# A change to a kernel

A Trainium2 kernel in raw Bass. Each change is traced through the code before it is run; then its result is given, and at the end why.

## The inputs

From the reference program:

~~~python
D_MODEL = 1024
BATCH = 1
SEQ = 256
DEPTH = 2
CHUNK = 64
MEM_LEN = 256
Q_BLOCK = 128
N_MIXERS = 2
DA_HEADS = 6
DA_HEAD_DIM = 64
DA_WIDTH = DA_HEADS * 2 * DA_HEAD_DIM
HG_HEADS = 6
HG_KEY_DIM = 128
HG_VAL_DIM = 128
HG_KEY_WIDTH = HG_HEADS * HG_KEY_DIM
HG_VAL_WIDTH = HG_HEADS * HG_VAL_DIM
MEM_HEADS = 4
MEM_HEAD_DIM = 64
MEM_WIDTH = MEM_HEADS * MEM_HEAD_DIM
MIX_WIDTH = DA_WIDTH + MEM_WIDTH
D_FF_DENSE = 2816
N_EXPERTS = 8
TOP_K = 2
D_FF_EXPERT = 3584
EPS = 1e-6
MASK_VALUE = -1e30
N_A = (DEPTH + 1) // 2
N_B = DEPTH // 2
F32 = jnp.float32
RET_HEADS = 4
RET_DK = 256
RET_DV = 512
RET_CHUNK = 128
MLA_HEADS = 8
MLA_NOPE = 128
MLA_ROPE = 64
MLA_V = 128
MLA_Q_RANK = 256
MLA_KV_RANK = 256
ATTN_Q_BLOCK = 128
MOBA_HEADS = 16
MOBA_DH = D_MODEL // MOBA_HEADS
MOBA_BLOCK = 256
MOBA_TOPK = 3
MOBA_Q_CHUNK = 32
ROPE_THETA = 10000.0
LN_EPS = 1e-5
RMS_EPS = 1e-6
NEG = -1e30
DN_ALPHA = (2.0 * DEPTH) ** 0.25
DN_BETA = (8.0 * DEPTH) ** -0.25
N_ODD = DEPTH // 2
def setup_inputs(seed=0):
    out = dict(first_inputs(seed))
    for name, value in second_inputs(seed + 1).items():
        if name != "x":
            out[name + "_2"] = value
    for name, value in third_inputs(seed + 2).items():
        if name != "x":
            out[name + "_3"] = value
    return out
def setup_inputs(seed=0):
    import zlib
    import numpy as np
    out = dict(_drawn_inputs(seed))
    spreads = {}
    factors = {'a_mem_norm': 8.0,
     'b_out_norm': 3.324,
     'b_mem_norm': 8.0,
     'q_norm_even_2': 8.0,
     'kv_norm_even_2': 8.0,
     'norm_post_3': 2.958,
     'mlstm_conv_b_3': 2.692}
    for name, (base, spread) in spreads.items():
        noise = np.random.default_rng([zlib.crc32(name.encode()), seed]).standard_normal(out[name].shape)
        drawn = base * np.exp(spread * noise) if base else spread * noise
        out[name] = __import__('jax').numpy.asarray(drawn.astype(out[name].dtype))
    for name, factor in factors.items():
        out[name] = (out[name] * factor).astype(out[name].dtype)
    return out
~~~

## The kernel

This version passes the check below. Parts that the changes do not touch are left out, as marked.

~~~python
from contextlib import ExitStack, contextmanager
import numpy as np
import concourse.bass as bass
from concourse import mybir
F32 = mybir.dt.float32
F32R = mybir.dt.float32r
I32 = mybir.dt.int32
U32 = mybir.dt.uint32
ACT = mybir.ActivationFunctionType
ALU = mybir.AluOpType
AX_X = mybir.AxisListType.X
ds = bass.ds
P = 128
S = 256
TT = S // P
D = 1024
# ... lines 17 to 23 stand in the diff
def constant_arrays():
    t = np.arange(S)
    c = {}
    c["ident"] = np.eye(P)
    c["upper"] = np.triu(np.ones((P, P)))
    c["ones"] = np.ones((P, P))
    def token_major(m):
        return m.reshape(TT, P, -1).transpose(1, 0, 2)
    causal = np.where(t[None, :] <= t[:, None], 0.0, NEG)
    c["causal"] = token_major(causal)
    allowed = (t[None, :] // 64) <= (t[:, None] // 64)
    dist = np.abs(t[:, None] - t[None, :]).astype(np.float32)
    biases = [np.where(allowed, -np.float32(s) * dist, NEG) for s in alibi_slopes(6)]
    c["alibi"] = np.stack([np.concatenate([b[P:, :], b[:P, :P]], 1) for b in biases], 1)
    rel = (t[None, :] - t[:, None]).astype(np.float64)
    log_g = np.log(1.0 - 2.0 ** (-5.0 - np.arange(4)))
    c["decay"] = np.stack([token_major(np.where(rel >= 0, np.exp(g * np.maximum(rel, 0)) / 16.0, 0.0))
                           for g in log_g], 1)
    j, tt = np.arange(P)[:, None], np.arange(P)[None, :]
    sums, masks = [np.where(j > tt, 1.0, 0.0)], []
    for half in (64, 32, 16, 8, 4, 2, 1):
        mid = (tt // (2 * half)) * 2 * half + half
        sums.append(np.where(tt >= mid, (j >= mid) & (j <= tt), (j > tt) & (j < mid)))
        s_, t_ = np.arange(P)[:, None], np.arange(P)[None, :]
        masks.append((s_ // (2 * half) == t_ // (2 * half)) & (s_ % (2 * half) < half) & (t_ % (2 * half) >= half))
    sums.append(np.where(j <= tt, 1.0, 0.0))
    masks.append(np.eye(P))
    c["levels"] = np.stack(sums, 1)
    c["level_masks"] = np.stack(masks, 1)
    pair = np.zeros((P, P))
    for i in range(0, P, 2):
        pair[i, i + 1], pair[i + 1, i] = -1.0, 1.0
    half = np.zeros((P, P))
    for b in (0, 64):
        for i in range(32):
            half[b + i, b + 32 + i], half[b + 32 + i, b + i] = -1.0, 1.0
    c["pair_rot"], c["half_rot"] = pair.T, half.T
    lin = np.linspace(0.0, 1.0, P, dtype=np.float32)
    ret = (np.float32(1.0) / (np.float32(10000.0) ** lin)).astype(np.float32)
    ang = (np.float32(1.0) / np.float32(10000.0) ** (np.arange(0, 64, 2, dtype=np.float32) / np.float32(64))
           ).astype(np.float32)
    c["freq"] = np.stack([np.repeat(ret[:64], 2), np.repeat(ret[64:], 2), np.tile(ang, 4)], 1)
    n_cmp = S // 16 - 1
    end = np.arange(n_cmp) * 16 + 31
    c["cmp_mask"] = token_major(np.where(end[None, :] <= t[:, None], 0.0, NEG))
    c["experts"] = np.tile(np.arange(8.0), (P, 1))
    c["slots"] = np.tile(np.arange(float(S)), (P, 1))
    return {k: np.ascontiguousarray(v.reshape(v.shape[0], -1), dtype=np.float32) for k, v in c.items()}
def column_table():
    rows, at = [], {}
    def add(key, name, offset, n):
        at[key] = sum(r[2] for r in rows)
        rows.append((name, offset, n))
    for key, n in (("a_norm_mix", 8), ("a_mem_norm", 8), ("b_norm_mix", 8), ("b_mem_norm", 8), ("dense_norm", 8),
                   ("moe_norm", 8), ("a_subln", 1), ("b_out_norm", 1), ("q_norm_even_2", 2), ("kv_norm_even_2", 2),
                   ("norm_pre_3", 8), ("mlstm_norm_3", 8), ("conf_ln_g_3", 8), ("conf_ln_b_3", 8),
                   ("conf_dw_b_3", 8), ("mlstm_conv_b_3", 16)):
        add(key, key, 0, n)
    add("shift", "b_ada_3", 0, 8)
    add("scale", "b_ada_3", 1024, 8)
    add("gate", "b_ada_3", 2048, 8)
    for key, off, n in (("qk", 0, 16), ("ao", 3072, 8), ("az", 4096, 8), ("ba", 5128, 8), ("bb", 6152, 8),
                        ("bz", 7176, 8), ("cq", 8200, 8), ("ckc", 9224, 2), ("cvc", 9480, 2), ("cks", 9736, 2),
                        ("ckw", 10248, 2), ("cz", 10784, 8), ("mg", 11808, 24)):
        add(key, "b_in_3", off, n)
    add("conv", "mlstm_conv_w_3", 0, 64)
    add("pe", "nsa_cmp_pe_3", 0, 64)
    add("dw", "conf_dw_w_3", 0, 248)
    return rows, at
COLUMN_ROWS, COL = column_table()
N_COLS = sum(r[2] for r in COLUMN_ROWS)
class Fields:
    pass
class Order:
    def __init__(self, eng, sem):
        self.eng, self.sem, self.n = eng, sem, 0
    def __call__(self, instruction):
        instruction.then_inc(self.sem, 1)
# ... lines 102 to 111 stand in the diff
def stage(k, name):
# ... lines 113 to 123 stand in the diff
    def whole(p):
        def part(a, b):
            rows = w[(k0 + a) * P:(k0 + b) * P, :].rearrange("(k p) c -> p k c", p=P)
            cols = c0 + p * width
            return (lambda slot: slot[:, a * width:b * width].rearrange("p (k c) -> p k c", k=b - a),
                    rows[:, :, ds(cols, width)])
        return [part(0, half), part(half, nk)]
    r = Fields()
    r.source = source or (src if callable(src) else lambda p: src)
    r.kind, r.src, r.evict, r.on, r.count, r.width, r.nk = kind, src, evict, on, count, width, nk
    r.acc, r.n, r.tiles, r.rows, r.loads, r.bias = acc, n, tiles, rows, loads or whole, bias
    r.split = isinstance(src, tuple)
    r.parts = (2 if width >= 2 * P else 1) if r.split else 0
    r.per_turn = SLOTS
    w_ = width // max(r.parts, 1)
    grid = lambda slot: slot[:, 0:nk * width].rearrange("p (k c) -> p k c", k=nk)
    r.by_rows = r.split and kind == "T" and r.parts == 2
    if r.by_rows:
        r.part_view = lambda slot, p, h: grid(slot)[:, h * (nk // 2):(h + 1) * (nk // 2), :]
        r.part_shape = lambda p: (nk // 2, width)
    else:
        r.part_view = lambda slot, p, h: grid(slot)[:, :, h * w_:(h + 1) * w_]
        r.part_shape = lambda p: (nk, w_)
    r.pieces = pieces
    return r
def grouped_loads(w, nk, outer, inner, pick):
    def loads(p):
        out = []
        for kk in range(nk):
            rows = pick(w[kk * P:(kk + 1) * P, :], p)
            out.append((lambda slot, kk=kk: slot[:, kk * outer * inner:(kk + 1) * outer * inner]
                        .rearrange("p (g c) -> p g c", g=outer), rows))
        return out
    return loads
def nonzero(value):
    return not isinstance(value, int) or value > 0
class Stream:
    def __init__(self, k):
        self.k = k
        self.jobs = []
        self.starts = []
        self.flat = []
        self.groups = self.halves = self.pairs = 0
        self.at = 0
    def add(self, runs):
        self.jobs.append(runs)
        self.starts.append(len(self.flat))
        for r in runs:
            r.first, r.group, r.halves, r.pairs = len(self.flat), self.groups, self.halves, self.pairs
            self.flat += [(r, p) for p in range(r.count)]
            self.groups += r.count // r.acc if r.kind not in ("experts", "routed") else 0
            self.halves += r.count * r.parts
            self.pairs += r.count * (r.parts == 2)
    def place(self, r, i, j):
        m, per = Fields(), r.per_turn
        m.r, m.j, m.i = r, j, i
        m.p = i * per + j
        m.number = i * per + (r.first + j)
        m.slot = (r.first + j) % SLOTS
        m.uses = i * (per // SLOTS) + (r.first + j) // SLOTS
        group = r.group + j // r.acc
        m.bank, m.before = group % SLOTS, i + group // SLOTS
        m.halves = i * (per * r.parts) + (r.halves + j * r.parts)
        m.pairs = i * (per * (r.parts == 2)) + (r.pairs + j * (r.parts == 2))
        return m
    def load(self, sp, r, i, j):
        m = self.place(r, i, j)
        if nonzero(m.uses):
            sp.wait_ge(self.k.panel_used, m.number - (SLOTS - 1))
        for dst, src in (r.loads(m.p) if r.kind != "experts" else r.expert_loads(i + j // r.per_turn, j % r.per_turn)):
            sp.dma_start(dst(self.k.ring[:, m.slot, :]), src).then_inc(self.k.panel_loaded[m.slot], 16)
    def load_range(self, sp, a, b):
        while a < b:
            r, p = self.flat[a]
            n = min(r.count - p, b - a)
            trips = n // r.per_turn if n >= 2 * r.per_turn and a >= SLOTS else 0
            if trips:
                with sp.Fori(0, trips) as i:
# ... lines 202 to 366 left out
            def _(sp):
                for dst, src in extra:
                    sp.dma_start(dst, src).then_inc(extra_loaded, 16)
                self.ahead(sp)
                if extra:
                    sp.wait_ge(extra_loaded, 16 * len(extra))
            @st.block.tensor
            def _(pe):
                beside = steps.get("pe")
                if features:
                    for c in range(DC):
                        turn(c)
                for r in runs:
                    if not beside and not features:
                        self.each(pe, r, lambda m: self.products(pe, m))
                        continue
                    for p in range(r.count):
                        self.products(pe, self.place(r, 0, p), by_chunk=features and r is runs[0] and p == 0)
                        if not beside:
                            continue
                        for step in beside.get(r.first - runs[0].first + p + 2, ()):
                            step()
            @st.block.scalar
            def _(act):
                self.each_with_next(act, runs, lambda m, halves=(0, 1): self.round_weights(act, m, halves),
                                    lambda m: evict(act, m, "act"), steps.get("act", {}))
            @st.block.vector
            def _(dve):
                self.each_with_next(dve, runs, lambda m, halves=(0, 1): self.rest_of_weights(dve, m, halves),
                                    lambda m: evict(dve, m, "dve"), steps.get("dve", {}), evict_first=norm)
            if "pool" in steps:
                @st.block.gpsimd
                def _(pool):
                    for step in steps["pool"]:
                        step()
# ... lines 402 to 426 left out
    return k.cols[:, COL[key] + c:COL[key] + c + 1]
def features_of(k, st, banks, x, out, gain, shift=None):
    nc = k.nc
    turned, high_ready, split = st.sem("turned"), st.sem("high_ready"), st.sem("features_split")
    def chunk(c):
        return k.ps[:, banks[c // 2], (c % 2) * S:(c % 2 + 1) * S]
    def turn(c):
        for t in range(TT):
            last = nc.tensor.matmul(chunk(c)[:, t * P:(t + 1) * P], x[:, t, c * P:(c + 1) * P], k.diag[:, t, :],
                                    start=True, stop=True)
        last.then_inc(turned, 1)
    def high(c):
        nc.scalar.wait_ge(turned, 2 * (c // 2) + 2)
        nc.scalar.activation(out[0][:, c, :], chunk(c), ACT.Identity, scale=gain(c),
                             bias=shift(c) if shift else 0.0).then_inc(high_ready, 1)
    def low(c):
        nc.vector.wait_ge(high_ready, 2 * (c // 2) + 2)
        hi = out[0][:, c, :].bitcast(F32)
        nc.vector.scalar_tensor_tensor(out[1][:, c, :], chunk(c), gain(c), hi, ALU.mult,
                                       ALU.subtract).then_inc(split, 1)
    return turn, high, low, split
def scales_of(k, st, eps=1e-6):
    nc = k.nc
    squares_summed, half_ready, root_ready = st.sem("squares_summed"), st.sem("half_ready"), st.sem("root_ready")
    scale_ready = st.sem("scale_ready")
    def squares(half, x, junk):
        if half:
            nc.scalar.wait_ge(squares_summed, 1)
        for t in range(TT):
            last = nc.scalar.activation(junk(t), x[:, t, half * 512:(half + 1) * 512], ACT.Square,
                                        accum_out=k.stat[:, 2 * half + t:2 * half + t + 1])
        last.then_inc(squares_summed, 1)
    def first_half():
        nc.vector.wait_ge(squares_summed, 1)
        nc.vector.tensor_scalar(k.stat[:, 4:6], k.stat[:, 0:2], 1.0 / D, eps, ALU.mult, ALU.add).then_inc(half_ready, 1)
    def roots():
        nc.scalar.wait_ge(squares_summed, 2)
        nc.scalar.wait_ge(half_ready, 1)
        for t in range(TT):
            last = nc.scalar.activation(k.stat[:, 6 + t:7 + t], k.stat[:, 2 + t:3 + t], ACT.Sqrt, scale=1.0 / D,
                                        bias=k.stat[:, 4 + t:5 + t])
        last.then_inc(root_ready, 1)
    def scales():
        nc.vector.wait_ge(root_ready, 1)
        nc.vector.reciprocal(k.stat[:, 6:8], k.stat[:, 6:8]).then_inc(scale_ready, 1)
        nc.vector.wait_ge(scale_ready, 1)
        for t in range(TT):
            nc.vector.tensor_scalar(k.diag[:, t, :], k.ident[:, :], k.stat[:, 6 + t:7 + t], None, ALU.mult)
    return squares, first_half, roots, scales
def residual_scales(k, st):
    squares, first_half, roots, scales = scales_of(k, st)
    run_ = k.stream.jobs[k.stream.at][0]
    junk = lambda t: k.ps[:, 6 + t, :]
    def added(half):
        m = k.stream.place(run_, 0, half)
        k.nc.scalar.wait_ge(k.group_read[m.bank], m.before + 1)
        squares(half, k.x, junk)
    return {"act": {2: [lambda: added(0)], 3: [lambda: added(1), roots]}, "dve": {2: [first_half], 3: [scales]}}
def input_scales(k, st):
    squares, first_half, roots, scales = scales_of(k, st)
    junk = lambda t: k.ps[:, 6 + t, :]
    return {"act": {3: [lambda: squares(0, k.x, junk), lambda: squares(1, k.x, junk)], 4: [roots]},
            "dve": {3: [first_half], 4: [scales]}}
def scaled_tokens(k, st, x, gain_row):
    def scale():
        for t in range(TT):
            k.nc.vector.scalar_tensor_tensor(k.xn[:, t, :], x[:, t, :], k.stat[:, 6 + t:7 + t], gain_row, ALU.mult,
                                             ALU.mult)
    return {"dve": {1: [scale]}}
def normed_features(k, name, x, out, gain=None, shift=None, eps=1e-6, second=None, zeros=None):
    nc = k.nc
    with stage(k, name) as st:
        squares_summed, mean_ready = st.sem("squares_summed"), st.sem("mean_ready")
        root_ready, scaled = st.sem("root_ready"), st.sem("scaled")
        transposed, dve_order = st.sem("transposed"), st.sem("dve_order")
        high_ready = st.sem("high_ready")
        y = k.xn if gain is not None else x
        split = isinstance(out, tuple)
        high = out[0] if split else out
        def chunk(c):
            return k.ps[:, c // 2, (c % 2) * S:(c % 2 + 1) * S]
        if zeros is not None:
            @st.block.gpsimd
            def _(pool):
                nc.gpsimd.memset(zeros, 0.0)
        @st.block.scalar
        def _(act):
            if gain is not None:
                for t in range(TT):
                    squares = k.ps[:, 4 + 2 * t:6 + 2 * t, :].rearrange("p b n -> p (b n)")
                    last = nc.scalar.activation(squares, x[:, t, :], ACT.Square, accum_out=k.stat[:, t:t + 1])
                last.then_inc(squares_summed, 1)
                act.wait_ge(mean_ready, 1)
                nc.scalar.activation(k.stat[:, 4:6], k.stat[:, 2:4], ACT.Sqrt).then_inc(root_ready, 1)
            for c in range(DC):
                act.wait_ge(transposed, c // 2 + 1)
                if gain is None:
                    last = nc.scalar.activation(high[:, c, :], chunk(c), ACT.Copy)
                else:
                    last = nc.scalar.activation(high[:, c, :], chunk(c), ACT.Identity, scale=gain(c),
                                                bias=shift(c) if shift else 0.0)
                if second:
                    last = nc.scalar.activation(second[0][0][:, c, :], chunk(c), ACT.Identity, scale=second[1](c))
                if c % 2:
                    last.then_inc(high_ready, 1)
        @st.block.vector
        def _(dve):
            o = Order(dve, dve_order)
            if gain is not None:
                dve.wait_ge(squares_summed, 1)
                nc.vector.tensor_scalar(k.stat[:, 2:4], k.stat[:, 0:2], 1.0 / D, eps, ALU.mult,
                                        ALU.add).then_inc(mean_ready, 1)
                dve.wait_ge(root_ready, 1)
                o(nc.vector.reciprocal(k.stat[:, 6:8], k.stat[:, 4:6]))
                for t in range(TT):
                    nc.vector.tensor_scalar(k.xn[:, t, :], x[:, t, :], k.stat[:, 6 + t:7 + t], None,
                                            ALU.mult).then_inc(scaled, 1)
            if not split:
                return
            for c in range(DC):
                dve.wait_ge(high_ready, c // 2 + 1)
                low, hi = out[1][:, c, :], out[0][:, c, :].bitcast(F32)
                if second:
                    nc.vector.scalar_tensor_tensor(second[0][1][:, c, :], chunk(c), second[1](c),
                                                   second[0][0][:, c, :].bitcast(F32), ALU.mult, ALU.subtract)
                if gain is None:
                    nc.vector.tensor_tensor(low, chunk(c), hi, ALU.subtract)
                elif shift is None:
                    nc.vector.scalar_tensor_tensor(low, chunk(c), gain(c), hi, ALU.mult, ALU.subtract)
                else:
                    o(nc.vector.tensor_scalar(chunk(c), chunk(c), gain(c), shift(c), ALU.mult, ALU.add))
                    nc.vector.tensor_tensor(low, chunk(c), hi, ALU.subtract)
        @st.block.tensor
        def _(pe):
            if gain is not None:
                pe.wait_ge(scaled, TT)
            for c in range(DC):
                for t in range(TT):
                    last = nc.tensor.transpose(k.ps[:, c // 2, (c % 2) * S + t * P:(c % 2) * S + (t + 1) * P],
                                               y[:, t, c * P:(c + 1) * P], k.ident[:, :])
                if c % 2:
                    last.then_inc(transposed, 1)
def feature_norm(k, name, x, heads, per, out, tmp, eps, pieces, center=False, gain=None, one_gain=None, shift=None,
                 gate=None):
    nc = k.nc
    with stage(k, name) as st:
        ones_ready, sums_ready = st.sem("ones_ready"), st.sem("sums_ready")
        centred, squared, squares_ready = st.sem("centred"), st.sem("squared"), st.sem("squares_ready")
        root_ready, dve_order, scaled = st.sem("root_ready"), st.sem("dve_order"), st.sem("scaled")
        silu_ready = st.sem("silu_ready")
        by_head = lambda y: y.rearrange("p (h g) n -> p h g n", h=heads)
        n = len(pieces)
        tokens = S if pieces[0][1] == (0, S) else P
        def of(y, p):
            (h0, h1), (t0, t1) = pieces[p]
            return by_head(y)[:, h0:h1, :, t0:t1]
        def sums(first_bank, p):
            (h0, h1), _ = pieces[p]
            return k.ps[:, first_bank + p % 2, 0:(h1 - h0) * tokens]
        def spread(row, p):
            (h0, h1), _ = pieces[p]
            return row.rearrange("p (h n) -> p h n", h=h1 - h0).unsqueeze(2).broadcast_to([P, h1 - h0, per, tokens])
        def root(p):
            (h0, h1), _ = pieces[p]
            return k.norm_row[:, (p % 2) * 512:(p % 2) * 512 + (h1 - h0) * tokens]
        @st.block.tensor
        def _(pe):
            pe.wait_ge(ones_ready, 1)
            def total(y, bank, p):
                (h0, h1), (t0, t1) = pieces[p]
                for h in range(h1 - h0):
                    for g in range(per):
                        last = nc.tensor.matmul(sums(bank, p)[:, h * tokens:(h + 1) * tokens], k.ones_n[:, :],
                                                y[:, (h0 + h) * per + g, t0:t1], start=(g == 0), stop=(g == per - 1))
                return last
            for s in range(n + 1):
                if s < n and center:
                    if s >= 2:
                        pe.wait_ge(centred, s - 1)
                    total(x, 0, s).then_inc(sums_ready, 1)
                if s >= 1:
                    pe.wait_ge(squared, s)
                    if s >= 3:
                        pe.wait_ge(root_ready, s - 2)
                    total(tmp, 4, s - 1).then_inc(squares_ready, 1)
# ... lines 612 to 921 left out
        def _(sp):
            for dst, src in extra:
                sp.dma_start(dst, src).then_inc(extra_loaded, 16)
            stream.ahead(sp)
            if extra:
                sp.wait_ge(extra_loaded, 16 * len(extra))
        if beside:
            @st.block.gpsimd
            def _(pool):
                for i in range(24):
                    request(i)
# ... lines 933 to 970 left out
        def _(act):
            def expert(e):
                def panel(c):
                    if c < gu:
                        act.wait_ge(k.panel_used, e * per + (r.first + c + 1))
                        if later(e, c // 2):
                            act.wait_ge(product_ready, e * gu + (c - 1))
                        nc.scalar.activation(gated[:, c % 2, :], k.ps[:, 2 * (c % 2), :],
                                             ACT.Silu).then_inc(silu_ready, 1)
                with_next(e, lambda m, halves=(0, 1): stream.round_weights(act, m, halves), panel)
            for c in range(DC):
                high(c)
            stream.open_stage(lambda m, halves: stream.round_weights(act, m, halves))
            over_experts(act, expert)
            for half in range(2):
                act.wait_ge(x_added, half + 1)
                squares(half, x, lambda t: k.ps[:, 2 * half + t, :])
            roots()
# ... lines 989 to 1530 left out
        def _(sp):
            for dst, src in pairs:
                sp.dma_start(dst, src).then_inc(loaded, 16)
            sp.wait_ge(loaded, 16 * len(pairs))
# ... lines 1535 to 1540 left out
        def _(act):
            for t in range(TT):
                squares = k.ps[:, 2 * t:2 * t + 2, :].rearrange("p b n -> p (b n)")
                last = nc.scalar.activation(squares, x[:, t, :], ACT.Square, accum_out=k.stat[:, t:t + 1])
            last.then_inc(squares_summed, 1)
            act.wait_ge(mean_ready, 1)
            nc.scalar.activation(k.stat[:, 4:6], k.stat[:, 2:4], ACT.Sqrt).then_inc(root_ready, 1)
        @st.block.vector
        def _(dve):
            o = Order(dve, dve_order)
            dve.wait_ge(squares_summed, 1)
            nc.vector.tensor_scalar(k.stat[:, 2:4], k.stat[:, 0:2], 1.0 / D, 1e-6, ALU.mult,
                                    ALU.add).then_inc(mean_ready, 1)
            dve.wait_ge(root_ready, 1)
            o(nc.vector.reciprocal(k.stat[:, 6:8], k.stat[:, 4:6]))
            for t in range(TT):
                nc.vector.scalar_tensor_tensor(out[:, t, :], x[:, t, :], k.stat[:, 6 + t:7 + t], gain_row,
                                               ALU.mult, ALU.mult)
# ... lines 1559 to 1610 left out
def setup(k, w, c, v):
# ... lines 1612 to 1626 left out
    with stage(k, "setup") as st:
        loaded, rows_loaded, lam_loaded = st.sem("loaded"), st.sem("rows_loaded"), st.sem("lam_loaded")
        zeroed, transposed, order = st.sem("zeroed"), st.sem("transposed"), st.sem("order")
# ... lines 1630 to 1632 left out
        def _(sp):
            sp.dma_start(k.x[:, :, :], w["x"].rearrange("(t p) d -> p t d", p=P)).then_inc(loaded, 16)
            sp.dma_start(v.mem_tok, w["mem"].rearrange("(t p) d -> p t d", p=P)).then_inc(loaded, 16)
            for dst, name in small:
                sp.dma_start(dst[:, :], c[name]).then_inc(loaded, 16)
            k.stream.load_range(sp, 0, SLOTS)
            sp.wait_ge(loaded, 16 * (2 + len(small)))
        @st.block.scalar
        def _(act):
            act.wait_ge(zeroed, 1)
            for dst, src in pieces[0::2]:
                act.dma_start(dst, src).then_inc(rows_loaded, 16)
            for i, name in enumerate(("a_lam_q1", "a_lam_k1", "a_lam_q2", "a_lam_k2")):
                act.dma_start(lam[:, i, :], w[name].flatten().partition_broadcast(P)).then_inc(lam_loaded, 16)
            act.wait_ge(lam_sums, 1)
            nc.scalar.activation(k.small[:, 2:4], k.small[:, 0:2], ACT.Exp).then_inc(lam_exps, 1)
        @st.block.gpsimd
        def _(pool):
            pool.wait_ge(zeroed, 1)
            for dst, src in pieces[1::2]:
                pool.dma_start(dst, src).then_inc(more_rows_loaded, 16)
        @st.block.tensor
        def _(pe):
            pe.wait_ge(rows_loaded, 16 * len(pieces[0::2]))
            pe.wait_ge(more_rows_loaded, 16 * len(pieces[1::2]))
            pe.wait_ge(loaded, 16 * (2 + len(small)))
            for i in range(5):
                last = nc.tensor.transpose(k.ps[:, i // 4, (i % 4) * P:(i % 4 + 1) * P], v.rows[:, i, :], k.ident[:, :])
            last.then_inc(transposed, 1)
        @st.block.vector
        def _(dve):
            o = Order(dve, order)
            nc.vector.memset(v.rows[:, 4, :], 0.0).then_inc(zeroed, 1)
# ... lines 1666 to 1701 left out
        def _(act):
            o = Order(act, act_order)
            nc.scalar.activation(v.k_tok.rearrange("p t n -> p (t n)"), fz, ACT.Sigmoid,
                                 scale=-1.0).then_inc(keys_ready, 1)
            o(nc.scalar.activation(t1, fz, ACT.Abs))
            o(nc.scalar.activation(t1, t1, ACT.Exp, scale=-1.0))
            nc.scalar.activation(t1, t1, ACT.Ln, bias=1.0).then_inc(log_ready, 1)
        @st.block.tensor
        def _(pe):
            for i in range(24):
                last = nc.tensor.matmul(k.ps[:, 6, i:i + 1], ada_sums[:, i * P:(i + 1) * P], k.ones[:, 0:1],
                                        start=True, stop=True)
            last.then_inc(ada_summed, 1)
            pe.wait_ge(keys_ready, 1)
            for h in range(HEADS1):
                for t in range(TT):
                    last = nc.tensor.transpose(k.ps[:, h // 2, (h % 2) * S + t * P:(h % 2) * S + (t + 1) * P],
                                               v.k_tok[:, t, h * P:(h + 1) * P], k.ident[:, :])
            last.then_inc(transposed, 1)
        @st.block.vector
        def _(dve):
            o = Order(dve, ada_order)
            dve.wait_ge(ada_summed, 1)
            o(nc.vector.tensor_tensor(ada, k.ps[:, 6, 0:24], k.cols[:, COL["shift"]:COL["shift"] + 24], ALU.add))
            nc.vector.scalar_tensor_tensor(ada[:, 8:16], ada[:, 8:16], 1.0,
                                           k.cols[:, COL["norm_pre_3"]:COL["norm_pre_3"] + 8], ALU.add, ALU.mult)
            dve.wait_ge(transposed, 1)
            nc.vector.tensor_copy(v.kT.rearrange("p c n -> p (c n)"),
                                  k.ps[:, 0:3, :].rearrange("p b n -> p (b n)"))
            dve.wait_ge(log_ready, 1)
            nc.vector.scalar_tensor_tensor(v.log_f.rearrange("p t n -> p (t n)"), fz, 0.0, t1, ALU.min,
                                           ALU.subtract)
# ... lines 1734 to 1785 left out
        def _(act):
            def copy_out(h):
                act.wait_ge(out_ready, h + 1)
                nc.scalar.activation(v.cat[:, h, :], k.ps[:, 7, (h % 2) * S:(h % 2 + 1) * S], ACT.Copy).then_inc(out_read, 1)
            for m in range(n):
                act.wait_ge(sums_ready, m + 1)
                if m >= 2:
                    act.wait_ge(decayed, m - 1)
                nc.scalar.activation(v.decays[:, (m % 2) * 8:(m % 2) * 8 + 8, :].rearrange("p l t -> p (l t)"),
                                     k.ps[:, 2 * (m % 2):2 * (m % 2) + 2, :].rearrange("p b n -> p (b n)"),
                                     ACT.Exp).then_inc(exp_done, 1)
                if m % 2 and m > 2:
                    copy_out((m - 3) // 2)
            copy_out(HEADS1 - 1)
# ... lines 1800 to 1967 left out
def rotation(k, st, pieces, partner, cos, sin, turned, first, tables_ready=None):
# ... lines 1969 to 2042 left out
        def _(dve):
            for h in range(RET_HEADS):
                dve.wait_ge(scores_ready, h + 1)
                if h >= 2:
                    dve.wait_ge(out_ready, h - 1)
                nc.vector.tensor_tensor(v.weights[:, 2 * (h % 2):2 * (h % 2) + 2, :],
                                        k.ps[:, h % 2, :].rearrange("p (b n) -> p b n", b=2),
                                        v.decay[:, 2 * h:2 * h + 2, :], ALU.mult).then_inc(decayed, 1)
        @st.block.scalar
        def _(act):
            for h in range(RET_HEADS):
                act.wait_ge(out_ready, h + 1)
                nc.scalar.activation(v.cat[:, 4 * h:4 * h + 4, :].rearrange("p c n -> p (c n)"),
                                     k.ps[:, 4 + 2 * (h % 2):6 + 2 * (h % 2), :].rearrange("p b n -> p (b n)"),
                                     ACT.Copy).then_inc(out_read, 1)
# ... lines 2058 to 2065 left out
        def _(sp):
            for dst, src in extra:
                sp.dma_start(dst, src).then_inc(extra_loaded, 16)
            if extra:
                sp.wait_ge(extra_loaded, 16 * len(extra))
        @st.block.scalar
        def _(act):
            act.dma_start(k.rows[:, 0, :], w_gain.partition_broadcast(P)).then_inc(loaded, 16)
            act.dma_start(k.rows[:, 1, :], w_bias.partition_broadcast(P)).then_inc(loaded, 16)
            act.wait_ge(mean_ready, 1)
            for t in range(TT):
                squares = k.ps[:, 4 + 2 * t:6 + 2 * t, :].rearrange("p b n -> p (b n)")
                last = nc.scalar.activation(squares, x[:, t, :], ACT.Square, bias=k.stat[:, 2 + t:3 + t],
                                            accum_out=k.stat[:, 4 + t:5 + t])
            last.then_inc(squares_summed, 1)
            act.wait_ge(variance_ready, 1)
            nc.scalar.activation(k.stat[:, 6:8], k.stat[:, 0:2], ACT.Sqrt).then_inc(root_ready, 1)
# ... lines 2083 to 2211 left out
def causal_conv(k, st, x_pad, out, taps, key, work, rounds, counts, bias=None, ready=None):
    n = out.shape[1]
    engine, sems = k.nc.vector, {}
    tap_done = st.sem("tap_done")
# ... lines 2216 to 2218 left out
    for c, _, t1 in work:
        sems[c] = (tap_done, position[(t1 - 1, c)] + 1)
# ... lines 2221 to 2235 left out
    return {"dve": spread_over([lambda tc=tc: step(*tc) for tc in order], counts)}, sems
# ... lines 2237 to 2353 left out
def conformer_conv(k, st, v, work, counts, ready=None):
    return causal_conv(k, st, v.u_pad, v.u, CONF_K, "dw", work, len(work), counts,
                       bias=lambda i: column(k, "conf_dw_b_3", i), ready=ready)[0]
def glu_steps(k, st, v):
# ... lines 2358 to 2360 left out
    def zeros():
# ... lines 2362 to 2371 left out
    steps["dve"] = {**steps["dve"], 0: [zeros], 3: [lambda: multiply(0)] + steps["dve"][3],
# ... lines 2373 to 2379 left out
        def _(dve):
            for j in range(2):
                for g in range(NSA_GROUPS):
                    t = v.ckv[:, 2 * j + g, :].rearrange("p (n l) -> p l n", l=16)
                    pe_ = k.cols[:, COL["pe"] + 32 * j:COL["pe"] + 32 * j + 32].unsqueeze(2)
                    for half in range(2):
                        nc.vector.tensor_tensor(
                            v.blocks[:, 32 * j + 16 * half:32 * j + 16 * half + 16, g * N_CMP:(g + 1) * N_CMP],
                            t[:, :, half:half + N_CMP],
                            pe_[:, 16 * half:16 * half + 16, :].broadcast_to([P, 16, N_CMP]), ALU.add)
        @st.block.scalar
        def _(act):
            act.dma_start(v.w2, w["nsa_cmp_w2_3"].rearrange("j (k p) c -> p (j k) c", p=P)).then_inc(loaded, 16)
            nc.scalar.activation(v.g3, v.g3, ACT.Sigmoid)
            act.wait_ge(loaded, 16)
# ... lines 2395 to 2399 left out
        def _(pe):
            n = 2 * N_CMP
            for c in range(4):
                last = nc.tensor.transpose(k.ps[:, 2, c * n:(c + 1) * n], v.hidden_tok[0:n, 0, c * P:(c + 1) * P],
                                           k.ident[0:n, 0:n])
            last.then_inc(turned, 1)
            pe.wait_ge(hidden_ready, 1)
            for c in range(2):
                last = nc.tensor.matmul(k.ps[:, 0, 0:2 * N_CMP], v.w2[:, c, :], v.hidden[:, c, :], start=(c == 0),
                                        stop=(c == 1))
            last.then_inc(ready, 1)
            for g in range(NSA_GROUPS):
                for c in range(2):
                    last = nc.tensor.matmul(k.ps[0:N_CMP, 1, g * P:(g + 1) * P],
                                            v.hidden[:, 2 + c, g * N_CMP:(g + 1) * N_CMP], v.w2[:, 2 + c, :],
                                            start=(c == 0), stop=(c == 1))
            last.then_inc(ready, 1)
        @st.block.vector
        def _(dve):
            dve.wait_ge(turned, 1)
            nc.vector.tensor_copy(v.hidden.rearrange("p c n -> p (c n)"),
                                  k.ps[:, 2, 0:8 * N_CMP]).then_inc(hidden_ready, 1)
            dve.wait_ge(ready, 1)
            nc.vector.tensor_copy(v.kc[:, 0, :], k.ps[:, 0, 0:2 * N_CMP])
            dve.wait_ge(ready, 2)
            nc.vector.tensor_copy(v.vc[0:N_CMP, :, :].rearrange("p g n -> p (g n)"), k.ps[0:N_CMP, 1, 0:2 * P])
# ... lines 2426 to 2451 left out
                                ALU.mult).then_inc(gains_ready, 1)
    return {"pe": {2: [spread]}, "dve": {3: [gains]}}
def add_gated(k, v):
    nc = k.nc
    with stage(k, "add_gated") as st:
        @st.block.vector
        def _(dve):
            nc.vector.tensor_tensor(k.x, k.x, v.o_tok, ALU.add)
def block3(k, w, c, v):
    s = k.stream
    normed_features(k, "norm_pre", k.x, k.h, lambda i: k.c_cols[:, 16 + i:17 + i],
                    lambda i: k.c_cols[:, 8 + i:9 + i], zeros=v.qk_pad[:, :, 0:QK_CONV - 1])
    s.stage("in_lstm", side=lambda st: qk_conv(k, st, v))
    mlstm(k, v)
    feature_norm(k, "mlstm_norm", v.ya, LSTM_HEADS, 2, v.ya, v.squares_a, 1e-5,
                 [((h, h + 1), WHOLE) for h in range(LSTM_HEADS)], center=True,
                 gain=lambda i: column(k, "mlstm_norm_3", i), gate=v.ao)
    s.stage("in_conv", side=lambda st: glu_steps(k, st, v))
    s.stage("in_sparse", side=lambda st: conformer_conv(
        k, st, v, [(c, 0, CONF_K) for c in (4, 5, 6, 7)],
        [(1, 4), (2, 18), (3, 18), (4, 18), (5, 8), (6, 8), (7, 8), (8, 8), (9, 2), (10, 18), (11, 14)]))
    compression_blocks(k, w, v)
    s.stage("compress", side=lambda st: conformer_conv(k, st, v, [(0, 0, CONF_K), (1, 0, CONF_K)],
                                                          [(0, 4), (1, 10), (2, 16), (3, 16), (4, 16)]))
    compressed_keys(k, v)
    feature_norm(k, "conformer_norm", v.u, 1, 8, v.yb, v.squares_b, 1e-5,
                 [((0, 1), (t * P, (t + 1) * P)) for t in range(TT)], center=True,
                 gain=lambda i: column(k, "conf_ln_g_3", i), shift=lambda i: column(k, "conf_ln_b_3", i), gate=v.bz)
    triangle = k.causal[:, 0:P]
    cmp_mask = k.cmp_mask[:, :].rearrange("p (t n) -> p t n", t=TT)
    groups = []
    for h in range(NSA_HEADS):
        g, q = h // (NSA_HEADS // NSA_GROUPS), v.cq[:, h, :]
        us = [unit([(q, v.kc[:, 0, g * N_CMP:(g + 1) * N_CMP])], lambda b, g=g: v.vc[0:N_CMP, g, :], P ** -0.5,
                   mask=cmp_mask, n=N_CMP, factor=v.g3[:, :, 3 * h], floor=True)]
        for i, (keys, vals) in enumerate(((v.ks, v.vs), (v.kw, v.vw))):
            us.append(unit([(q, keys[:, g, :])], lambda b, g=g, vals=vals: vals[:, b, g * P:(g + 1) * P], P ** -0.5,
                           mask=triangle, causal=True, factor=v.g3[:, :, 3 * h + 1 + i]))
        groups.append((us, 0, P, v.yc[:, h, :], v.cz[:, h, :]))
    attention(k, "sparse_attention", groups, v.work)
    s.stage("merge_gates")
    s.stage("branches", side=lambda st: merge_steps(k, st, v), source=v.branches,
            extra=[(k.rows[:, 0, :], w["norm_post_3"].flatten().partition_broadcast(P))])
    s.stage("out_merged", side=lambda st: gate_gains(k, st, v), source=[v.merged_parts])
    final_norm(k, v.o_tok, k.rows[:, 0, :], v.o_tok)
    add_gated(k, v)
AREA = 21250
def build(nc, w, c, out, parts=(1, 2, 3)):
    k = Fields()
    k.nc = nc
    def sb(name, shape, dt=F32):
        return nc.alloc_sbuf_tensor(name, shape, dt)
    k.ring = sb("ring", [P, SLOTS, SLOT])
    k.w_hi, k.w_lo = sb("w_hi", [P, 2, SLOT // 2], F32R), sb("w_lo", [P, 2, SLOT // 2], F32R)
    k.x, k.xn = sb("x_tokens", [P, TT, D])[:, :, :], sb("xn", [P, TT, D])[:, :, :]
    k.h = (sb("h_hi", [P, DC, S], F32R)[:, :, :], sb("h_lo", [P, DC, S], F32R)[:, :, :])
    base = nc.sbuf_base
    arena = sb("arena", [P, AREA])
    def pair_part(name, at, chunks):
        return nc.alloc_sbuf_tensor_at(name, [P, chunks, S], F32R, offset=arena_base + at * 4)[:, :, :]
    arena_base = -(-base // 32) * 32
    k.pair_part = pair_part
    k.halves_at = lambda name, at: nc.alloc_sbuf_tensor_at(name, [P, SLOT // 2], F32R, offset=arena_base + at * 4)[:, :]
    k.area = lambda at, chunks, n=S: arena[:, at:at + chunks * n].rearrange("p (c n) -> p c n", c=chunks)
    k.ident, k.ones, k.upper = sb("ident", [P, P]), sb("ones", [P, P]), sb("upper", [P, P])
    k.pair_rot, k.half_rot = sb("pair_rot", [P, P]), sb("half_rot", [P, P])
    k.ones_n, k.causal, k.freq = sb("ones_n", [P, P]), sb("causal", [P, TT * S]), sb("freq", [P, 3])
    k.cmp_mask, k.experts = sb("cmp_mask", [P, TT * 15]), sb("experts", [P, 8])[:, :]
    k.cols, k.rows = sb("cols", [P, 640]), k.xn
    k.norm_row = k.xn.rearrange("p t n -> p (t n)")
    k.diag = sb("diag", [P, TT, P])[:, :, :]
    k.stat, k.soft = sb("stat", [P, 8]), sb("soft", [P, 2, 8])[:, :, :]
    k.small, k.small_u = sb("small", [P, 64]), sb("small_u", [P, 16], U32)
    k.eps_cols, k.ones_row, k.neg_lam = sb("eps_cols", [P, 2]), sb("ones_row", [1, P]), sb("neg_lam", [P, TT])
    k.eps = lambda e: k.eps_cols[:, 0:1] if e == 1e-6 else k.eps_cols[:, 1:2]
    k.lam_in = k.xn[:, 0, 0:256].rearrange("p (i n) -> p i n", i=4)
    k.logits, k.expert_weights = sb("logits", [P, TT, 8])[:, :, :], sb("expert_weights", [P, TT, 8])[:, :, :]
    k.order = sb("order", [P, 8], I32)
    k.pos = sb("positions", [P, S], I32)
# ... lines 2531 to 2536 stand in the diff
    k.first_half_used = nc.alloc_semaphore("first_half_used")
    k.group_read = [nc.alloc_semaphore(f"group_read{i}") for i in range(SLOTS)]
    k.stream = Stream(k)
    v1 = plan_block1(k, w)
    v2 = plan_block2(k, w) if 2 in parts else None
    v3 = plan_block3(k, w) if 3 in parts else None
    if 1 not in parts:
        k.stream = Stream(k)
        v2 = plan_block2(k, w) if 2 in parts else None
        v3 = plan_block3(k, w) if 3 in parts else None
    assert nc.sbuf_base >= arena_base + 4 * AREA
    setup(k, w, c, v1)
    if 1 in parts:
        with nc.allow_non_contiguous_dma(reason="1024 values of c, one to a partition and chunk"):
            block1(k, w, c, v1)
    if 2 in parts:
        block2(k, w, c, v2, loads_block3(k, w, v3) if v3 else ())
    if 3 in parts:
        block3(k, w, c, v3)
    stored = nc.alloc_semaphore("stored")
    with stage(k, "store") as st:
        @st.block.sync
        def _(sp):
            sp.dma_start(out.rearrange("(t p) d -> p t d", p=P), k.x).then_inc(stored, 16)
            sp.wait_ge(stored, 16)
def laid_out(name, a):
    a = np.ascontiguousarray(a)
    if name in ("x", "mem"):
        return a.reshape(S, D)
    if name == "moe_w_gate_up":
        a = a.reshape(EXPERTS, DC, P, 2, GATE_PANELS, 256).transpose(0, 4, 2, 1, 3, 5)
        return np.ascontiguousarray(a).reshape(-1, SLOT)
    if name == "moe_w_down":
        a = a.reshape(EXPERTS, DOWN_PANELS, 4, P, D).transpose(0, 1, 3, 2, 4)
        return np.ascontiguousarray(a).reshape(-1, SLOT)
    if name.startswith("dense_w"):
        return a
    if a.ndim >= 3:
        return a.reshape(a.shape[1:])
    return a
def kernel(**inputs):
    import concourse.bacc as bacc
    from concourse.bass_utils import run_bass_kernel_spmd
    nc = bacc.Bacc("TRN2", target_bir_lowering=False, num_devices=1)
    arrays, w, c = {}, {}, {}
    for name, a in inputs.items():
        if name == "b_lb_logits":
            continue
        a = laid_out(name, a)
        arrays[f"in_{name}"] = a
        w[name] = nc.dram_tensor(f"in_{name}", a.shape, mybir.dt.from_np(a.dtype), kind="ExternalInput").ap()
    for name, a in constant_arrays().items():
        arrays[f"const_{name}"] = a
        c[name] = nc.dram_tensor(f"const_{name}", a.shape, F32, kind="ExternalInput").ap()
    out = nc.dram_tensor("out", [S, D], F32, kind="ExternalOutput").ap()
    build(nc, w, c, out)
    r = run_bass_kernel_spmd(nc, [arrays], core_ids=[0])
    return r.results[0]["out"].reshape(1, S, D)
~~~

## The check

Each version is built for the chip and then run in the instruction-level simulator with its race detector on. The run must end, and the outputs must be finite and agree with the reference within bounds. A version can fail by a data race, a semaphore race, a deadlock, NaN or inf, wrong values, a read of memory that it has not written, or a refusal by the build. The simulator fills memory that was never written with NaN and refuses most reads of bytes that still belong to an earlier tile.

## Change 1, to the kernel above

~~~diff
--- before.py
+++ after.py
@@ -17,7 +17,7 @@
 DC = D // P
 SLOTS = 3
 SLOT = 4096
-STAGE_SEMS = range(190, 232)
+STAGE_SEMS = (range(148, 190), range(190, 232))
 NEG = -1e30
 def alibi_slopes(n):
     return 2.0 ** (-8.0 * np.arange(1, n + 1) / n)
@@ -102,10 +102,10 @@
         self.n += 1
         self.eng.wait_ge(self.sem, self.n)
 class Stage:
-    def __init__(self, nc, block, stack):
-        self.nc, self.block, self.stack, self.n = nc, block, stack, 0
+    def __init__(self, nc, block, stack, sems):
+        self.nc, self.block, self.stack, self.sems, self.n = nc, block, stack, sems, 0
     def sem(self, name):
-        s = self.stack.enter_context(self.nc.semaphore(name, num=STAGE_SEMS[self.n]))
+        s = self.stack.enter_context(self.nc.semaphore(name, num=self.sems[self.n]))
         self.n += 1
         return s
 @contextmanager
@@ -113,11 +113,16 @@
     nc = k.nc
     with ExitStack() as stack:
         with nc.Block(no_gpsimd_drain=True) as block:
-            st = Stage(nc, block, stack)
+            if k.used_sems:
+                @block.gpsimd
+                def _(pool):
+                    pool.sem_clear(k.used_sems)
+            sems = STAGE_SEMS[k.stages % 2]
+            st = Stage(nc, block, stack, sems)
             st.name = name
             yield st
-        if st.n:
-            nc.all_engine_barrier(sems_to_clear=range(STAGE_SEMS[0], STAGE_SEMS[0] + st.n))
+        k.stages += 1
+        k.used_sems = range(sems[0], sems[0] + st.n) if st.n else None
 def run(kind, w, c0, src, evict, on="act", count=1, width=512, nk=DC, k0=0, acc=1, n=S, tiles=TT,
         rows=P, loads=None, bias=None, pieces=None, source=None):
     half = nk // 2
@@ -2531,6 +2536,7 @@
     k.c_cols, k.lstm = sb("c_cols", [P, 32]), sb("lstm", [P, 56])
     k.i_f, k.g3 = sb("i_f", [P, TT, 8])[:, :, :], sb("g3", [P, TT, 24])[:, :, :]
     k.ps = nc.alloc_psum_tensor("ps", [P, 8, 512], F32)
+    k.stages, k.used_sems = 0, None
     k.panel_used = nc.alloc_semaphore("panel_used")
     k.panel_loaded = [nc.alloc_semaphore(f"panel_loaded{i}") for i in range(SLOTS)]
     k.hi_ready, k.lo_ready = nc.alloc_semaphore("hi_ready"), nc.alloc_semaphore("lo_ready")
~~~

### Trace

1. The hunks, in order.
- `STAGE_SEMS` changes from one range, 190..231, to a pair: 148..189 and 190..231.
- `Stage` takes `sems`, and `sem(name)` takes its number from `self.sems[self.n]`.
- `stage()` gains a Pool function holding `pool.sem_clear(k.used_sems)` and picks the bank by `k.stages % 2`. It loses `nc.all_engine_barrier(sems_to_clear=...)` after the block, and sets `k.stages` and `k.used_sems`.
- `build` sets `k.stages, k.used_sems = 0, None`.
- No buffer, PSUM bank, shape or operand changes.

2. Initialisation. `k.stages` and `k.used_sems` are set before `k.stream = Stream(k)`, the plans and `setup(k, w, c, v1)`. The first `with stage(k, ...)` that `build` runs is in `setup`, so both fields exist when first read. With `k.used_sems` None no clear is emitted, and the bank is `STAGE_SEMS[0]`. Each bank has 232-190 = 190-148 = 42 numbers, the same capacity per stage as before. That closes the indexing.

3. First trips by hand.
- Stage 0 (`setup`) uses 148 and up, say n0 numbers. It ends with `used_sems = range(148, 148+n0)` and `stages = 1`.
- Stage 1 starts with Pool clearing 148..148+n0-1, while its own semaphores come from 190 up.
- Stage 2 starts with Pool clearing stage 1's range from 190, and itself uses 148 up.

In any one stage the numbers being cleared and the numbers in use lie in different banks. A clear therefore cannot erase a count of the stage it runs in.

4. A stage without semaphores, near the end. Say `final_norm` is stage m on bank b. `add_gated` is m+1: its Pool function clears `final_norm`'s range, it takes no semaphore itself, and `used_sems` becomes None. `store` is m+2, on bank b again: it has no clear to do and uses only `stored`, from `alloc_semaphore`. Would skipping the clear at m+2 leave bank b dirty? No, because m+1 already cleared it. Bank 1-b was cleared at stage m. No range is dropped when n = 0.

5. Is the clear of stage N's numbers in stage N+1 ordered after stage N's last wait? That depends on the end of `nc.Block`. The old explicit barrier ran only `if st.n`. In the passing code `add_gated` has no semaphore and so no explicit barrier, yet its vector add writes `k.x`, which the sync queue's DMA in `store` then reads. Nothing else printed orders those two. A race-free version therefore requires the block exit itself to order the vector engine's completion before the next block's sync queue. On that evidence the block ends in a barrier, and the removed one was a second. Stage N's waits precede that exit on each queue, and the clear follows it.

6. Is the clear ordered before stage N+2's first increment? The clear sits on Pool inside block N+1, and the exit of block N+1 stands between it and every instruction of N+2. The flag `no_gpsimd_drain=True` raises the question whether Pool joins that exit. The name says that a drain is omitted, not the barrier. The Trainium skill separates engine instructions from sequencer instructions, and semaphore operations are run by the sequencer. A clear at the head of Pool's stream would then be executed before Pool reaches the exit. The block's body is not printed, but this reading orders the clear.

7. Late increments. Could an increment of stage N land after the clear?
- DMA increments are waited for: in `setup`, `loaded` by `sp.wait_ge(loaded, 16 * (2 + len(small)))`, and `rows_loaded` and `more_rows_loaded` by the tensor queue. In `s.stage`, `extra_loaded` is waited for at `16 * len(extra)`.
- `lam_loaded`'s wait falls in omitted lines.
- Compute increments, such as the last `dve_order` or `split`, belong to engines whose completion the block exit must cover, by step 5.

No printed increment escapes.

8. Pool data work. `normed_features` with `zeros` runs `nc.gpsimd.memset(zeros, 0.0)` on `v.qk_pad[:, :, 0:QK_CONV - 1]` with no semaphore. The next stage, `in_lstm`, holds `qk_conv`, which works on that buffer. Formerly a block exit and then an explicit barrier stood between them; now only the exit does, and it skips the Pool drain. Does the memset still complete before the read? The skill warns that a sequencer-only increment does not signal completion of an engine instruction, and that a drain is needed for a standalone barrier. If the exit's barrier lets Pool signal undrained, this is a data race. If the barrier drains each engine itself and the flag drops only an additional drain, it is ordered. The printed lines do not settle this. Step 5 shows the exit completing vector work, not Pool work. The suspicion stays open as the main risk.

9. Two Pool functions in one block. With `zeros`, with `"pool" in steps`, or with `beside`, a second `@block.gpsimd` can appear; in `setup` none is added, since `used_sems` is None. For `norm_pre` the order is `sem_clear`, then the memset, if the decorator appends. Nothing printed refuses a second function for an engine. The order between the two would not matter either, since the ranges are disjoint from the stage's own work.

10. Numbers 148..189 against the allocated semaphores. The printed `alloc_semaphore` calls are `panel_used`, three `panel_loaded`, `hi_ready`, `lo_ready`, `first_half_used`, three `group_read` and `stored`, with a few in unprinted lines. The skill gives 256 semaphores per core. The persistent ones are few, and they are named without a number. Where the allocator starts is not printed. No printed number lies in 148..189, so a collision cannot be read from the code.

11. Cross-stage counters. `panel_used`, `panel_loaded`, `hi_ready` and `group_read` are outside both banks, so their running values survive as before, and `sync` may run ahead as it did. `sem_clear` covers only `sems[0]` to `sems[0] + st.n`, exactly the numbers taken.

12. Weighing. Alternation and clearing are consistent on every trip. The riskiest new ordering is that of the Pool memset and Pool clear against the next stage, now carried by the block exit alone. The line that speaks for that exit being a full barrier is `nc.vector.tensor_tensor(k.x, k.x, v.o_tok, ALU.add)` in a stage that never had the explicit one. The forecast is a pass, with a data race on the padded columns as the leading alternative and a semaphore number collision after it.

Verdict before the run: it passes the check (chance of passing: 64 in 100).

### Result

The version failed with a data race.

~~~text
RaceCondition: Single-core race (core 0)
READ(arena) without proper synchronization with prior op WRITE(arena) which is Pool instruction #48, but this READ is only synchronized with Pool instructions through #4.
Prior Instruction I-22917 :  PL Memset out=[dt.float32@arena_set+9792:[[21250, 128], [259, 16], [1, 3]]] mode=Const constant=0 
Current Instruction I-24167 : DVE TensorScalarPtr wait:S[group_read1]>=21 out=[dt.float32@arena_set+13936:[[21250, 128], [1, 256]]] in=[dt.float32@arena_set+9792:[[21250, 128], [1, 256]], dt.float32@cols_set+238:[[640, 128], [1, 1]]] op0=AluOpType.mult reverse0=False op1=AluOpType.bypass reverse1=False apply_transpose=False is_tensor_scalar_addr=False is_scalar_tensor_tensor=False is_tensor_tensor_scan=False negate_second_output=False  update:S[tap_done]++1
~~~

## Trying a fix

Step 8 found this: WRITE(arena), Pool #48, is `nc.gpsimd.memset(zeros, 0.0)` on three columns; the READ, I-24167 on the vector engine, knows Pool only through #4. Deleting `nc.all_engine_barrier` set it off. The memset needs a completion increment awaited by vector, the reading engine, inside its own block.

~~~diff
--- before.py
+++ after.py
@@ -505,5 +505,5 @@
         root_ready, scaled = st.sem("root_ready"), st.sem("scaled")
         transposed, dve_order = st.sem("transposed"), st.sem("dve_order")
-        high_ready = st.sem("high_ready")
+        high_ready, zeroed = st.sem("high_ready"), st.sem("zeroed")
         y = k.xn if gain is not None else x
         split = isinstance(out, tuple)
@@ -514,5 +514,5 @@
             @st.block.gpsimd
             def _(pool):
-                nc.gpsimd.memset(zeros, 0.0)
+                nc.gpsimd.memset(zeros, 0.0).then_inc(zeroed, 1)
         @st.block.scalar
         def _(act):
@@ -547,4 +547,6 @@
                     nc.vector.tensor_scalar(k.xn[:, t, :], x[:, t, :], k.stat[:, 6 + t:7 + t], None,
                                             ALU.mult).then_inc(scaled, 1)
+            if zeros is not None:
+                dve.wait_ge(zeroed, 1)
             if not split:
                 return
~~~

The increment rides on the memset and the vector queue waits for it before `norm_pre` ends, so the reads in `in_lstm` follow the write, and the next stage's clear follows the increment. The stage takes seven semaphores of 42, and Pool waits for nothing new, so no cycle arises. The remaining risk is another Pool instruction in omitted lines of block 3 that also leaned on the removed barrier; the earlier blocks ran without a message. Chance of passing: 80 in 100.

The patched version passed the check.

The run confirms that an awaited completion on the memset cures the race, with the two banks kept and the barrier still left out; nothing ran on a chip. The forecast's "seven semaphores of 42" is false: `zeroed` makes eight, and calls without `zeros` take it too. The try's "awaited by vector" is stricter than the rule: a wait for the same increment on Pool itself, before the exit that Pool joins, would give the order too. Vector waits before its low-half loop, though nothing in that loop reads the padding.

## Why change 1 failed

The deciding rule, that an undrained Pool exit does not carry completion, comes from the flag and the message. The Trainium skill's PSUM page agrees: a sequencer increment may fire while engine work is in flight. Before the change `if st.n:` held, and the barrier ordered the pair. On a chip the order is missing too; whether the short memset would ever be late was not run.

The trace in hindsight. Step 8 asked the right question, said "The printed lines do not settle this" and left the suspicion open. Step 12 overrode it by letting `nc.vector.tensor_tensor(k.x, k.x, v.o_tok, ALU.add)` speak for "a full barrier". That add is vector work; it shows nothing about Pool, whose drain `no_gpsimd_drain=True` switches off by name.

The body of the block's exit is not printed, but the printed code pointed to the failure: the memset has no `then_inc`, and the only other order printed was the deleted barrier. Step 5 calling the removed barrier "a second" was therefore false for Pool data work. Step 7's claim that the block exit must cover compute engines' completion extends beyond the vector engine without evidence.

The second alternative named in step 12, a collision of semaphore numbers, did not show in the patched version, which keeps the two banks; a simulator pass does not settle it for a chip.

To carry over. When an all-engine barrier after a block with `no_gpsimd_drain=True` is removed, check every Pool data instruction in such blocks whose bytes are used later for something that orders its completion before that use: a completion increment that the user waits for, or that Pool or another engine waits for before an exit or wait which the use follows, or a drain of Pool. Evidence that the exit orders another engine does not cover Pool.
